# A change to a kernel

A Trainium2 kernel in raw Bass for eight cores. Each change is traced through the code before it is run; then its result is given, and at the end why.

## The inputs

From the reference program:

~~~python
D_MODEL = 1024
BATCH = 8
SEQ = 2048
DEPTH = 1
DEC_BATCH = 16
DEC_SEQ = 16
PAST_LEN = 2048
CHUNK = 64
RET_HEADS = 4
RET_DK = 128
RET_DV = 128
RET_THETA = 10000.0
RET_W = RET_HEADS * RET_DV
SWA_HEADS = 8
SWA_KV_HEADS = 2
SWA_HD = 64
SWA_REP = SWA_HEADS // SWA_KV_HEADS
SWA_WINDOW = 128
SWA_NB = SWA_WINDOW // CHUNK
SWA_ROT_DIM = SWA_HD // 4
SWA_THETA = 500000.0
SWA_W = SWA_HEADS * SWA_HD
MIX_W = RET_W + SWA_W
D_FF = 4 * D_MODEL
PROJ_SPLITS = (RET_HEADS * RET_DK, RET_HEADS * RET_DK, RET_W, RET_W, SWA_W, SWA_KV_HEADS * SWA_HD, SWA_KV_HEADS * SWA_HD)
PROJ_OFFSETS = tuple(int(o) for o in np.cumsum(PROJ_SPLITS)[:-1])
PROJ_W = int(sum(PROJ_SPLITS))
ALPHA = (2.0 * DEPTH) ** 0.25
BETA = (8.0 * DEPTH) ** -0.25
LN_EPS = 1e-5
GN_EPS = 1e-5
NEG_INF = -1e30
def setup_inputs(seed: int = 0) -> dict:
    key = jax.random.key(seed)
    ks = jax.random.split(key, 16)
    win = min(SWA_WINDOW, PAST_LEN)
    f32 = jnp.float32
    return {
        "x_prompt": jax.random.normal(ks[0], (BATCH, SEQ, D_MODEL), f32),
        "x_sample": jax.random.normal(ks[1], (DEC_BATCH, DEC_SEQ, D_MODEL), f32),
        "cache_swa_k": jax.random.normal(ks[2], (DEPTH, DEC_BATCH, win, SWA_KV_HEADS, SWA_HD), f32),
        "cache_swa_v": jax.random.normal(ks[3], (DEPTH, DEC_BATCH, win, SWA_KV_HEADS, SWA_HD), f32),
        "state_ret": 0.5 * jax.random.normal(ks[4], (DEPTH, DEC_BATCH, RET_HEADS, RET_DK, RET_DV), f32),
        "w_in": jax.random.normal(ks[5], (DEPTH, D_MODEL, PROJ_W), f32) * D_MODEL ** -0.5,
        "ret_gn_w": 1.0 + 0.02 * jax.random.normal(ks[6], (DEPTH, RET_W), f32),
        "swa_sinks": 0.5 * jax.random.normal(ks[7], (DEPTH, SWA_HEADS), f32),
        "w_out": jax.random.normal(ks[8], (DEPTH, MIX_W, D_MODEL), f32) * (MIX_W ** -0.5) * BETA,
        "ln1_w": 1.0 + 0.02 * jax.random.normal(ks[9], (DEPTH, D_MODEL), f32),
        "ln1_b": 0.02 * jax.random.normal(ks[10], (DEPTH, D_MODEL), f32),
        "w_up": jax.random.normal(ks[11], (DEPTH, D_MODEL, D_FF), f32) * D_MODEL ** -0.5,
        "w_down": jax.random.normal(ks[12], (DEPTH, D_FF, D_MODEL), f32) * (D_FF ** -0.5) * BETA,
        "ln2_w": 1.0 + 0.02 * jax.random.normal(ks[13], (DEPTH, D_MODEL), f32),
        "ln2_b": 0.02 * jax.random.normal(ks[14], (DEPTH, D_MODEL), f32),
    }
~~~

## The kernel

This version passes the check below. Parts that the changes do not touch are left out, as marked.

~~~python
import contextlib
import numpy as np
import concourse.bass as bass
import concourse.mybir as mybir
from concourse.bass_utils import run_bass_kernel_spmd
F32 = mybir.dt.float32
BF16 = mybir.dt.bfloat16
AF = mybir.ActivationFunctionType
ALU = mybir.AluOpType
AX = mybir.AxisListType
D = 1024
SEQ = 2048
NTP = 16
NT = 17
PROJ_W = 2816
D_FF = 4096
ALPHA = 2.0 ** 0.25
LN_EPS = 1e-5
GN_EPS = 1e-5
PAST = 2048
CT = {}
_off = 0
# ... lines 23 to 26 left out
NCT = _off
RTW = 216
def _lg():
    return np.log1p(-(2.0 ** (-5.0 - np.arange(4, dtype=np.float64))))
# ... lines 31 to 33 left out
    def put(name, arr):
        o, w = CT[name]
        arr = np.asarray(arr, np.float64)
        tab[:arr.shape[0], o:o + w] = arr.reshape(arr.shape[0], w)
# ... lines 38 to 69 left out
COLS = {"sq": (2048, 2560), "skv": (2560, 2816), "q": (0, 512), "k": (512, 1024), "v": (1024, 1536), "g": (1536, 2048)}
GROUPS = ("sq", "skv", "q", "k", "v", "g")
NGRP = len(GROUPS)
NS = NT
def tile_of(s):
    return NTP if s == 0 else s - 1
def rows_of(t):
    return 64 if t == NTP else 128
def chunk_index(s, cc):
    return 0 if s == 0 else 2 * s - 1 + cc
def chunks_of(s):
    return (0,) if s == 0 else (0, 1)
def key_chunks(s, cc):
    return min(3, 2 * (s - 1) + cc + 1)
def n_kv(s):
    return s + 2
BLK = [[0, 1, 2], [3, 4, 5], [6, 7, 8], [9, 10, 11], [12, 13, 14, 15]]
BCOL = [416, 384, 384, 384, 512]
NU = 20
def parts(u):
    return BLK[u % 5] + ([NTP] if u % 5 == 0 else [])
DN0 = [0]
for _u in range(NU):
    DN0.append(DN0[-1] + 2 * len(parts(_u)))
UNIT_SEQ = [("down", 0), ("up", 1)]
# ... lines 95 to 98 left out
BLOCK_OF = {t: b for b, tl in enumerate(BLK) for t in tl}
def y_index(t, u=None):
    return [x for v in range(15, 20) for x in parts(v)].index(t)
def build_nc():
    nc = bass.Bass("TRN2", target_bir_lowering=False)
    def din(name, shape):
        return nc.dram_tensor(name, list(shape), F32, kind="ExternalInput").ap()
    def dout(name, shape):
        return nc.dram_tensor(name, list(shape), F32, kind="ExternalOutput").ap()
# ... lines 108 to 134 left out
    with es:
        def sem(name):
            return es.enter_context(nc.semaphore(name))
        def sb(name, shape, dt, stack=None):
            return (stack or es).enter_context(nc.sbuf_tensor(name, list(shape), dt))
        WA = sb("WA", [128, 8 * PROJ_W], BF16)
        WIN0 = {"sq": 0, "skv": 4096, "q": 6144, "k": 10240, "v": 14336, "g": 18432}
        def w_in_sb(name):
            w = COLS[name][1] - COLS[name][0]
            return WA[:, WIN0[name]:WIN0[name] + 8 * w].rearrange("p (k e) -> p k e", k=8)
        WB = sb("WB", [128, 8192], BF16)
        Wo = WB[:, :].rearrange("p (k e) -> p k e", k=8)
        yacc = sb("yacc", [128, NT, D], F32)
        lnw_b = sb("lnw_b", [128, D], F32)
# ... lines 149 to 164 left out
        PB = [es.enter_context(nc.psum_tensor("pb%d" % i, [128, 512], F32)) for i in range(8)]
        def heads(ap, d=64):
            return ap.rearrange("p (h d) -> p h d", d=d)
        def h4(ap):
            return ap.rearrange("p (h n) -> p h n", h=4)
        es1 = contextlib.ExitStack()
        def sb1(name, shape, dt):
            return sb(name, shape, dt, es1)
# ... lines 173 to 178 left out
        def C(name, rows=128):
            o, w = CT[name]
            return ctab[0:rows, o:o + w]
# ... lines 182 to 197 left out
        S = sb1("S", [128, 4, 128], F32)
# ... lines 199 to 203 left out
        on = sb1("on", [128, 512], F32)
# ... lines 205 to 212 left out
        P = [sb1("P%d" % i, [128, 768], BF16) for i in range(2)]
        PT = [sb1("PT%d" % i, [128, 6, 128], BF16) for i in range(2)]
# ... lines 215 to 227 left out
        hr = [sb("hr%d" % i, [128, 512], BF16) for i in range(2)]
        hT = [sb("hT%d" % i, [128, 8, 512], BF16) for i in range(2)]
        x1T += [sb("x1T%d" % b, [128, 8, BCOL[b]], BF16) for b in range(1, 5)]
        wsp = sb("wsp", [128, 2048], BF16)
        d_ctab, d_gn, d_ln1, d_ln2, d_sink, d_xc = (sem(n) for n in ("d_ctab", "d_gn", "d_ln1", "d_ln2", "d_sink", "d_xc"))
        d_win = {n: sem("d_win_" + n) for n in GROUPS}
        d_wo = sem("d_wo")
        def pair(name):
            return [sem(name + "%d" % i) for i in range(2)]
        d_rtab, d_xb, d_xT, d_x, d_qkT, d_sq, d_PT, d_mr, d_ms, d_st, d_rets = (pair(n) for n in (
            "d_rtab", "d_xb", "d_xT", "d_x", "d_qkT", "d_sq", "d_PT", "d_mr", "d_ms", "d_st", "d_rets"))
        d_os, d_ck, d_ckT, d_cv, d_kvs, d_kvp, d_retp, d_y = (sem(n) for n in (
            "d_os", "d_ck", "d_ckT", "d_cv", "d_kvs", "d_kvp", "d_retp", "d_y"))
        d_wup = [[sem("d_wup%d_%d" % (i, k)) for k in range(4)] for i in range(2)]
        d_wdn = [[sem("d_wdn%d_%d" % (i, k)) for k in range(4)] for i in range(2)]
        d_x1T = pair("d_x1T")
        (g_xs0, g_init, g_sink, g_q, g_k, g_S, g_lve, g_lrs0, g_lrs, g_lnw, g_x1, g_ts, g_gve, g_grs, g_mix, g_qtm0, g_qtm, g_kS,
         g_os, g_hT, g_e1, g_e2, g_e3, g_rs2, g_w2) = (sem(n) for n in (
             "g_xs0", "g_init", "g_sink", "g_q", "g_k", "g_S", "g_lve", "g_lrs0", "g_lrs", "g_lnw", "g_x1", "g_ts", "g_gve", "g_grs",
             "g_mix", "g_qtm0", "g_qtm", "g_kS", "g_os", "g_hT", "g_e1", "g_e2", "g_e3", "g_rs2", "g_w2"))
        p_proj, p_sc, p_o, p_kv, p_ss, p_pv, p_op, p_up, p_dn = (sem(n) for n in (
            "p_proj", "p_sc", "p_o", "p_kv", "p_ss", "p_pv", "p_op", "p_up", "p_dn"))
        (a_gcol, a_wo, a_sq, a_V, a_kvf, a_v, a_th, a_Sb, a_ex, a_sexp, a_lnn, a_x1bf, a_hr, a_n2) = (sem(n) for n in (
            "a_gcol", "a_wo", "a_sq", "a_V", "a_kvf", "a_v", "a_th", "a_Sb", "a_ex", "a_sexp", "a_lnn", "a_x1bf",
            "a_hr", "a_n2"))
        (v_rq, v_rk, v_sr, v_sq, v_sk, v_skf, v_mx, v_nm, v_den, v_rden, v_pvn, v_mask, v_S, v_gst, v_gmv, v_gate, v_gn, v_oadd,
         v_lst, v_lmv, v_lst2, v_st2, v_w2, v_yadd, v_y) = (sem(n) for n in (
             "v_rq", "v_rk", "v_sr", "v_sq", "v_sk", "v_skf", "v_mx", "v_nm", "v_den", "v_rden", "v_pvn", "v_mask", "v_S", "v_gst",
             "v_gmv", "v_gate", "v_gn", "v_oadd", "v_lst", "v_lmv", "v_lst2", "v_st2", "v_w2", "v_yadd", "v_y"))
        s_ph2 = sem("s_ph2")
        BANK = {"sq": 0, "skv": 1, "q": 2, "k": 0, "v": 1, "g": 2}
        B_SC, B_O, B_SWA, B_PV = 3, 4, (5, 6), (7, 4)
        def n_x(s):
            return 16 * ((s + 1) // 2) if s % 2 else 32 + 16 * (s // 2)
        def n_ms(s):
            return 32 * ((s + 1) // 2) if s % 2 else 32 * (s // 2)
        def n_PT(s, cc):
            return 16 * (s + 1 if cc == 0 else s)
        def wup(bi, kc):
            if bi == 0:
                return WA[:, kc * 1024:(kc + 1) * 1024]
            if kc < 6:
                return WA[:, 16384 + kc * 1024:16384 + (kc + 1) * 1024]
            return wsp[:, (kc - 6) * 1024:(kc - 5) * 1024]
        def wdn(bi, fc):
            if bi == 0:
                return WA[:, 8192 + fc * 1024:8192 + (fc + 1) * 1024]
            return WB[:, fc * 1024:(fc + 1) * 1024]
        def up_bank(fc):
            return 2 + fc % 2
        def dn_bank(n):
            return 4 + n % 4
        def rows_y(t):
            return slice(64, 96) if t == NTP else slice(0, 128)
        def tensor_program(pe):
            def proj(s, name):
                R = rows_of(tile_of(s))
                c0, c1 = COLS[name]
                if s == 0:
                    pe.wait_ge(d_win[name], 16)
                for kc in range(8):
                    ins = pe.matmul(PB[BANK[name]][0:R, 0:c1 - c0], lhsT=xT[s % 2][:, kc, 0:R], rhs=w_in_sb(name)[:, kc, :],
                                    start=(kc == 0), stop=(kc == 7))
                ins.then_inc(p_proj, 1)
            def proj_sq(s):
                pe.wait_ge(d_xT[s % 2], 16 * (s // 2 + 1))
                if s >= 3:
                    pe.wait_ge(v_oadd, 2 * (s - 3) + 1)
                if s >= 1:
                    pe.wait_ge(v_rk, s)
                proj(s, "sq")
            def proj_skv(s):
                if s >= 3:
                    pe.wait_ge(v_oadd, 2 * (s - 3) + 2)
                if s >= 1:
                    pe.wait_ge(a_v, s)
                proj(s, "skv")
            def proj_q(s):
                if s >= 1:
                    pe.wait_ge(v_gate, s)
                proj(s, "q")
            def proj_k(s):
                pe.wait_ge(v_sq, s + 1)
                proj(s, "k")
            def proj_v(s):
                pe.wait_ge(v_sk, s + 1)
                proj(s, "v")
            def proj_g(s):
                pe.wait_ge(v_rq, s + 1)
                proj(s, "g")
            def ret_scores(s):
                R, p = rows_of(tile_of(s)), s % 2
                pe.wait_ge(d_qkT[p], 16 * (s // 2 + 1))
                if s >= 1:
                    pe.wait_ge(v_S, n_kv(s - 1))
                for h in range(4):
                    ins = pe.matmul(PB[B_SC][0:R, h * 128:h * 128 + R], lhsT=qkT[p][:, 4 + h, 0:R], rhs=qkT[p][:, h, 0:R],
                                    start=True, stop=True)
                ins.then_inc(p_sc, 1)
            def ret_outputs(s):
# ... lines 328 to 332 left out
                if s == 0:
                    pe.wait_ge(a_Sb, 2)
                    pe.wait_ge(g_qtm, 2)
                elif s >= 2:
                    pe.wait_ge(a_Sb, s + 1)
# ... lines 338 to 407 left out
            def out_proj(s):
                R, p = rows_of(tile_of(s)), s % 2
                pe.wait_ge(d_mr[p], 16 * (s // 2 + 1))
                if s == 0:
                    pe.wait_ge(a_wo, 8)
                    pe.wait_ge(g_os, 1)
                else:
                    pe.wait_ge(d_ms[p], n_ms(s))
                for hf in range(2):
# ... lines 417 to 420 left out
                    elif s >= 1:
                        pe.wait_ge(v_oadd, 2 * (s - 1) + hf + 1)
                    for kc in range(8):
                        if kc < 4:
# ... lines 425 to 439 left out
            def mlp_up(u):
                grp, b = u // 5, u % 5
                bi, use, ncol = grp % 2, 16 * (grp // 2 + 1), BCOL[b]
                if u == 0:
                    pe.wait_ge(v_gate, NS)
                    pe.wait_ge(v_S, n_kv(NS - 1))
                if grp == 0:
# ... lines 447 to 449 left out
                for fc in range(8):
                    n = 8 * u + fc
                    if n >= 2:
                        pe.wait_ge(a_hr, n - 1)
                    for kc in range(8):
                        if b == 0 and fc == 0 and kc % 2 == 0:
# ... lines 456 to 459 left out
            def mlp_down(u):
                grp, b = u // 5, u % 5
                bi, use = grp % 2, 16 * (grp // 2 + 1)
                for ti, t in enumerate(parts(u)):
                    for hf in range(2):
                        n = DN0[u] + 2 * ti + hf
                        if n >= 4:
                            pe.wait_ge(v_yadd, n - 3)
                        for fc in range(8):
                            if ti == 0 and hf == 0:
                                pe.wait_ge(g_hT, 8 * u + fc + 1)
                                if b == 0 and fc % 2 == 0:
                                    pe.wait_ge(d_wdn[bi][fc // 2], use)
                            lhsT = hT[u % 2][:, fc, 384:416] if t == NTP else hT[u % 2][:, fc, ti * 128:(ti + 1) * 128]
                            ins = pe.matmul(PB[dn_bank(n)][rows_y(t), :], lhsT=lhsT, rhs=wdn(bi, fc)[:, hf * 512:(hf + 1) * 512],
                                            start=(fc == 0), stop=(fc == 7))
                        ins.then_inc(p_dn, 1)
            for s in range(NS):
                nxt = s + 1 < NS
# ... lines 479 to 506 left out
        def scalar_program(act):
            def sq_copy(s):
                R = rows_of(tile_of(s))
                act.wait_ge(p_proj, NGRP * s + 1)
                if s >= 1:
                    act.wait_ge(d_sq[(s - 1) % 2], 48 * ((s - 1) // 2 + 1))
                act.copy(sqk_tm[0:R, 0:512].rearrange("p (r g d) -> p g r d", r=4, g=2),
                         PB[BANK["sq"]][0:R, :].rearrange("p (g r d) -> p g r d", g=2, r=4)).then_inc(a_sq, 1)
# ... lines 515 to 558 left out
            def sink_exp(s):
                w = 2 if s == 0 else 8
                act.wait_ge(g_ts, s + 1)
                act.activation(sexp[s % 2][:, 0:w], ts[:, 0:w], AF.Exp).then_inc(a_sexp, 1)
            def v_decay(s):
                R = rows_of(tile_of(s))
                dv = C("dv_s" if s == 0 else "dv", R)
                act.wait_ge(p_proj, NGRP * s + 5)
                if s >= 2:
                    act.wait_ge(p_kv, s)
                for h in range(4):
                    ins = act.activation(v2[s % 2][0:R, h * 128:(h + 1) * 128], PB[BANK["v"]][0:R, h * 128:(h + 1) * 128],
                                         AF.Copy, scale=dv[:, h:h + 1])
                ins.then_inc(a_v, 1)
            def gate_tanh(s):
                R = rows_of(tile_of(s))
                act.wait_ge(p_proj, NGRP * s + 6)
                if s >= 2:
                    act.wait_ge(v_gn, s - 1)
                act.activation(gw[s % 2][0:R, :], PB[BANK["g"]][0:R, :], AF.Tanh, scale=0.5).then_inc(a_th, 1)
            def state_cast(s):
                if s == 0:
                    for b in range(2):
                        act.wait_ge(d_st[b], 16)
                        act.copy(Sb_s[b][:, :, :], S_s[b][:, :, :]).then_inc(a_Sb, 1)
                elif s >= 2:
                    act.wait_ge(v_S, n_kv(s - 1))
                    act.wait_ge(p_o, s)
                    act.copy(Sb[:, :, :], S[:, :, :]).then_inc(a_Sb, 1)
            def ln_normalise(s):
                t = tile_of(s)
                R = rows_of(t)
                act.wait_ge(g_lrs, s + 1)
                act.activation(yacc[0:R, t, :], yacc[0:R, t, :], AF.Identity, bias=nmr[0:R, :], scale=lrs[0:R, :]).then_inc(a_lnn, 1)
            def scale_w_out():
                act.wait_ge(d_gn, 16)
                act.mul(gcol[:, :], gcol[:, :], 0.5 / ALPHA).then_inc(a_gcol, 1)
                act.wait_ge(a_gcol, 1)
                act.wait_ge(d_wo, 48)
                for kc in range(8):
                    if kc < 4:
                        act.activation(Wo[:, kc, :], yacc[:, 8 + kc, :], AF.Copy, scale=gcol[:, kc:kc + 1]).then_inc(a_wo, 1)
                    else:
                        act.mul(Wo[:, kc, :], yacc[:, 8 + kc, :], 1.0 / ALPHA).then_inc(a_wo, 1)
            def x1_cast(t):
                n, R = X1_ORDER.index(t), rows_of(t)
                act.wait_ge(g_x1, n + 1)
                if n >= 2:
                    act.wait_ge(d_x1T[n % 2], n_x(n - 2))
                act.copy(x1bf[n % 2][0:R, :], yacc[0:R, t, :]).then_inc(a_x1bf, 1)
            def relu(u, fc):
                n, ncol = 8 * u + fc, BCOL[u % 5]
                act.wait_ge(p_up, n + 1)
                if n >= 2:
                    act.wait_ge(g_hT, n - 1)
                act.activation(hr[n % 2][:, 0:ncol], PB[up_bank(fc)][:, 0:ncol], AF.Relu).then_inc(a_hr, 1)
            def y_normalise(u, ti):
                t = parts(u)[ti]
                rs = rows_y(t)
                act.wait_ge(g_rs2, (u - 15) + 1 if u < NU - 1 else 5 + ti)
                act.activation(yacc[rs, t, :], yacc[rs, t, :], AF.Identity, bias=nmr4[rs, ti:ti + 1],
                               scale=lrs4[rs, ti:ti + 1]).then_inc(a_n2, 1)
            act.wait_ge(d_ctab, 16)
            sq_copy(0)
# ... lines 623 to 661 left out
        def vector_program(dve):
            TT = dve.tensor_tensor
            n_sr = [0]
            def rope_sq(s):
                R, rtb = rows_of(tile_of(s)), rtab[s % 2]
                ps = PB[BANK["sq"]][0:R, :].rearrange("p (h d) -> p h d", d=64)[:, :, 0:16]
                dve.wait_ge(d_rtab[s % 2], 16 * (s // 2 + 1))
                dve.wait_ge(a_sq, s + 1)
                TT(srA[0:R, 0:8, :].rearrange("p h (two i) -> p h two i", two=2), ps.rearrange("p h (two i) -> p h two i", two=2),
                   rtb[0:R, 192:200].unsqueeze(1).unsqueeze(1).broadcast_to([R, 8, 2, 8]), op=ALU.mult)
                TT(srB[0:R, 0:8, :], ps, rtb[0:R, 200:216].unsqueeze(1).broadcast_to([R, 8, 16]), op=ALU.mult).then_inc(v_sr, 1)
                n_sr[0] += 1
                dve.wait_ge(v_sr, n_sr[0])
                out = sqk_tm[0:R, 0:512].rearrange("p (r g d) -> p g r d", r=4, g=2)
                A = srA[0:R, 0:8, :].rearrange("p (g r) i -> p g r i", g=2)
                B = srB[0:R, 0:8, :].rearrange("p (g r) i -> p g r i", g=2)
                TT(out[:, :, :, 0:8], A[:, :, :, 0:8], B[:, :, :, 8:16], op=ALU.add)
                TT(out[:, :, :, 8:16], A[:, :, :, 8:16], B[:, :, :, 0:8], op=ALU.add).then_inc(v_sq, 1)
            def rope_sk(s):
                R, rtb = rows_of(tile_of(s)), rtab[s % 2]
                ps = PB[BANK["skv"]][0:R, 0:128].rearrange("p (h d) -> p h d", d=64)[:, :, 0:16]
                dve.wait_ge(a_V, s + 1)
                if s in (0, NS - 1):
                    dve.wait_ge(a_kvf, 2 if s == 0 else 4)
                TT(srA[0:R, 8:10, :].rearrange("p h (two i) -> p h two i", two=2), ps.rearrange("p h (two i) -> p h two i", two=2),
                   rtb[0:R, 192:200].unsqueeze(1).unsqueeze(1).broadcast_to([R, 2, 2, 8]), op=ALU.mult)
                TT(srB[0:R, 8:10, :], ps, rtb[0:R, 200:216].unsqueeze(1).broadcast_to([R, 2, 16]), op=ALU.mult).then_inc(v_sr, 1)
                n_sr[0] += 1
                dve.wait_ge(v_sr, n_sr[0])
                A, B = srA[0:R, 8:10, :], srB[0:R, 8:10, :]
                out = heads(sqk_tm[0:R, 512:640])
                TT(out[:, :, 0:8], A[:, :, 0:8], B[:, :, 8:16], op=ALU.add)
                TT(out[:, :, 8:16], A[:, :, 8:16], B[:, :, 0:8], op=ALU.add).then_inc(v_sk, 1)
                if s in (0, NS - 1):
                    outf = heads(skf[0:R, :])
                    TT(outf[:, :, 0:8], A[:, :, 0:8], B[:, :, 8:16], op=ALU.add)
                    TT(outf[:, :, 8:16], A[:, :, 8:16], B[:, :, 0:8], op=ALU.add).then_inc(v_skf, 1)
            def rope_products(s, name, done):
                R, rtb = rows_of(tile_of(s)), rtab[s % 2]
                bank = PB[BANK[name]][0:R, :]
                TT(rA[0:R, :].rearrange("p (h i) -> p h i", i=64), bank.rearrange("p (h i) -> p h i", i=64),
                   rtb[0:R, 0:64].unsqueeze(1).broadcast_to([R, 8, 64]), op=ALU.mult)
                TT(h4(rB[0:R, :]), h4(bank), rtb[0:R, 64:192].unsqueeze(1).broadcast_to([R, 4, 128]), op=ALU.mult).then_inc(done, 1)
            def rope_q(s):
                if s == 0:
                    dve.wait_ge(d_rtab[0], 16)
                if s >= 1:
                    dve.wait_ge(g_k, s)
                dve.wait_ge(p_proj, NGRP * s + 3)
                rope_products(s, "q", v_rq)
            def rope_k(s):
                dve.wait_ge(g_q, s + 1)
                dve.wait_ge(p_proj, NGRP * s + 4)
                rope_products(s, "k", v_rk)
# ... lines 716 to 738 left out
                def slots(g):
                    return PB[B_PV[g]][:, 0:65 * n].rearrange("p (f e) -> p f e", e=65)
# ... lines 741 to 758 left out
            def ret_mask(s):
                R = rows_of(tile_of(s))
                dve.wait_ge(p_sc, s + 1)
                if s == 0:
                    dve.wait_ge(d_ctab, 16)
                else:
                    dve.wait_ge(p_o, s)
                cm = C("cm_s", 64).rearrange("p (h n) -> p h n", h=4) if s == 0 else h4(C("cm"))
                TT(scT[0:R, :, 0:R], h4(PB[B_SC][0:R, :])[:, :, 0:R], cm, op=ALU.mult).then_inc(v_mask, 1)
            def state_update(s):
                if s == 0:
# ... lines 770 to 781 left out
            def gn_stats(s):
                R = rows_of(tile_of(s))
                dve.wait_ge(p_o, s + 1)
                for h in range(4):
                    ins = dve.bn_stats(gst[0:R, h, :], PB[B_O][0:R, h * 128:(h + 1) * 128])
                ins.then_inc(v_gst, 1)
                dve.wait_ge(v_gst, s + 1)
                for h in range(4):
                    ins = dve.bn_aggr(gmv[0:R, h, :], gst[0:R, h, :])
                ins.then_inc(v_gmv, 1)
            def gate(s):
                R, p = rows_of(tile_of(s)), s % 2
                dve.wait_ge(a_th, s + 1)
                dve.scalar_tensor_tensor(gw[p][0:R, :], gw[p][0:R, :], 1.0, PB[BANK["g"]][0:R, :], op0=ALU.add,
                                         op1=ALU.mult).then_inc(v_gate, 1)
            def gn_gate(s):
                R, p = rows_of(tile_of(s)), s % 2
                dve.wait_ge(v_gmv, s + 1)
                dve.wait_ge(v_gate, s + 1)
                if s >= 1:
                    dve.wait_ge(g_mix, s)
                for h in range(4):
                    hs = slice(h * 128, (h + 1) * 128)
                    ins = dve.scalar_tensor_tensor(on[0:R, hs], PB[B_O][0:R, hs], gmv[0:R, h, 0:1], gw[p][0:R, hs],
                                                   op0=ALU.subtract, op1=ALU.mult)
                ins.then_inc(v_gn, 1)
            def residual(s):
                t = tile_of(s)
                R = rows_of(t)
                dve.wait_ge(d_x[s % 2], n_x(s))
                for hf in range(2):
                    dve.wait_ge(p_op, 2 * s + hf + 1)
                    ysl = yacc[0:R, t, hf * 512:(hf + 1) * 512]
                    TT(ysl, ysl, PB[hf][0:R, :], op=ALU.add).then_inc(v_oadd, 1)
                dve.wait_ge(v_oadd, 2 * s + 2)
                if s >= 1:
                    dve.wait_ge(g_lrs, s)
                ln_stats(s, yacc[:, t, :], R)
            def ln_stats(n, src, R):
                for hf in range(2):
                    ins = dve.bn_stats(lst[0:R, hf, :], src[0:R, hf * 512:(hf + 1) * 512])
                ins.then_inc(v_lst, 1)
                dve.wait_ge(v_lst, n + 1)
                dve.bn_aggr(lmv[0:R, :], lst[0:R, :, :]).then_inc(v_lmv, 1)
            def y_add(u, ti):
                t = parts(u)[ti]
                rs, b = rows_y(t), u % 5
                if u < 5:
                    dve.wait_ge(a_x1bf, X1_ORDER.index(t) + 1)
                    if t == NTP:
                        dve.wait_ge(d_xc, 32)
                for hf in range(2):
                    n = DN0[u] + 2 * ti + hf
                    dve.wait_ge(p_dn, n + 1)
                    if u >= 5:
                        dve.wait_ge(v_yadd, DN0[u - 5] + 2 * ti + hf + 1)
                    ysl = yacc[rs, t, hf * 512:(hf + 1) * 512]
                    if u < 5:
                        dve.scalar_tensor_tensor(ysl, ysl, ALPHA, PB[dn_bank(n)][rs, :], op0=ALU.mult, op1=ALU.add).then_inc(v_yadd, 1)
                    else:
                        TT(ysl, ysl, PB[dn_bank(n)][rs, :], op=ALU.add).then_inc(v_yadd, 1)
            def y_stats(u, ti):
                t = parts(u)[ti]
                rs, k = rows_y(t), y_index(t)
                dve.wait_ge(v_yadd, DN0[u] + 2 * ti + 2)
                if ti == 0 and u >= 16:
                    dve.wait_ge(g_rs2, u - 15)
                for hf in range(2):
                    ins = dve.bn_stats(lst4[rs, ti, hf, :], yacc[rs, t, hf * 512:(hf + 1) * 512])
                ins.then_inc(v_lst2, 1)
                dve.wait_ge(v_lst2, k + 1)
                dve.bn_aggr(lmv4[rs, ti, :], lst4[rs, ti, :, :]).then_inc(v_st2, 1)
            n_w2 = [0]
            def y_weight(u, ti):
                t = parts(u)[ti]
                rs = rows_y(t)
                dve.wait_ge(a_n2, y_index(t) + 1)
                dve.wait_ge(d_ln2, 32)
                TT(yacc[rs, t, :], yacc[rs, t, :], lnw_b[rs, :], op=ALU.mult).then_inc(v_w2, 1)
                n_w2[0] += 1
                dve.wait_ge(v_w2, n_w2[0])
            def y_bias(u, ti):
                t = parts(u)[ti]
                rs = rows_y(t)
                TT(yacc[rs, t, :], yacc[rs, t, :], lnb_b[rs, :], op=ALU.add).then_inc(v_y, 1)
            rope_sq(0)
            rope_sk(0)
            rope_q(0)
            rope_k(0)
            gate(0)
            dve.wait_ge(g_init, 1)
            for s in range(NS + 1):
# ... lines 874 to 891 left out
                    state_update(s)
                    gn_stats(s)
                if nxt:
                    gate(s + 1)
                if s < NS:
                    gn_gate(s)
                if s >= 1:
                    residual(s - 1)
            for kind, u in UNIT_SEQ:
                if kind == "up":
                    if u >= 17:
                        for ti in range(len(parts(u - 2))):
                            y_weight(u - 2, ti)
                            y_bias(u - 2, ti)
                elif u < NU - 1:
                    for ti in range(len(parts(u))):
                        y_add(u, ti)
                        if u >= 15:
                            y_stats(u, ti)
            for ti in range(4):
                y_add(NU - 1, ti)
                y_stats(NU - 1, ti)
                if ti < 3:
                    dve.wait_ge(g_w2, ti + 1)
                    y_bias(NU - 2, ti)
            for ti in range(4):
                if ti < 2:
                    dve.wait_ge(g_w2, 4 + ti)
                else:
                    y_weight(NU - 1, ti)
                y_bias(NU - 1, ti)
        def gpsimd_program(pool):
            TT = pool.tensor_tensor
            def load_xb(s):
                i = s % 2
                if s >= 2:
                    pool.wait_ge(d_xT[i], 16 * (s // 2))
                pool.dma_start(out=xb[i][:, :], in_=xp[(s - 1) * 128:s * 128, :]).then_inc(d_xb[i], 16)
            def load_w_in(name):
                c0, c1 = COLS[name]
                pool.dma_start(out=w_in_sb(name), in_=w_in[:, c0:c1].rearrange("(k p) e -> p k e", p=128)
                               ).then_inc(d_win[name], 16)
            def rope_add(s, name, off):
                R, p = rows_of(tile_of(s)), s % 2
                A, B = h4(rA[0:R, :]), h4(rB[0:R, :])
                out = h4(qk_tm[p][0:R, off:off + 512])
                TT(out[:, :, 0:64], A[:, :, 0:64], B[:, :, 64:128], op=ALU.add)
                return TT(out[:, :, 64:128], A[:, :, 64:128], B[:, :, 0:64], op=ALU.add)
            def rope_q(s):
                pool.wait_ge(v_rq, s + 1)
                if s >= 2:
                    pool.wait_ge(d_qkT[s % 2], 16 * (s // 2))
                    pool.wait_ge(p_kv, s)
                rope_add(s, "q", 0).then_inc(g_q, 1)
            def rope_k(s):
                pool.wait_ge(v_rk, s + 1)
                rope_add(s, "k", 512).then_inc(g_k, 1)
            def state_scale(s):
                if s == 0:
                    for b in range(2):
                        pool.wait_ge(a_Sb, b + 1)
                        TT(S_s[b][:, :, :], S_s[b][:, :, :], C("gc_s").unsqueeze(2).broadcast_to([128, 4, 128]),
                           op=ALU.mult).then_inc(g_S, 1)
                elif s >= 2:
                    pool.wait_ge(a_Sb, s + 1)
                    TT(S[:, :, :], S[:, :, :], C("gc").unsqueeze(2).broadcast_to([128, 4, 128]), op=ALU.mult).then_inc(g_S, 1)
            def ln_rstd(s):
                R = rows_of(tile_of(s))
                pool.wait_ge(v_lmv, s + 1)
                if s >= 1:
                    pool.wait_ge(a_lnn, s)
                TT(lve[0:R, :], lmv[0:R, 1:2], C("epsl", R), op=ALU.add).then_inc(g_lve, 1)
                pool.wait_ge(g_lve, s + 1)
                TT(lrs[0:R, :], lve[0:R, :], C("nhalf", R)[:, 0:1], op=ALU.pow).then_inc(g_lrs0, 1)
                pool.wait_ge(g_lrs0, s + 1)
                pool.tensor_scalar(nmr[0:R, :], lmv[0:R, 0:1], lrs[0:R, :], -1.0, op0=ALU.mult, op1=ALU.mult).then_inc(g_lrs, 1)
            def ln_weight(s):
                t = tile_of(s)
                R = rows_of(t)
                if s == 0:
                    pool.wait_ge(d_ln1, 32)
                pool.wait_ge(a_lnn, s + 1)
                TT(yacc[0:R, t, :], yacc[0:R, t, :], lnw_b[0:R, :], op=ALU.mult).then_inc(g_lnw, 1)
            def ln_bias(s):
                t = tile_of(s)
                R = rows_of(t)
                pool.wait_ge(g_lnw, s + 1)
                TT(yacc[0:R, t, :], yacc[0:R, t, :], lnb_b[0:R, :], op=ALU.add).then_inc(g_x1, 1)
            def sink_logits(s):
                ci = chunk_index(s, chunks_of(s)[-1])
                pool.wait_ge(v_nm, ci + 1)
                if s >= 1:
                    pool.wait_ge(a_sexp, s)
                if s == 0:
                    TT(ts[:, 0:2], nm[0][:, 0:2], nsink_s[:, :], op=ALU.subtract).then_inc(g_ts, 1)
                else:
                    TT(ts[:, :], nm[s % 2][:, :], nsink[:, :], op=ALU.subtract).then_inc(g_ts, 1)
            def gn_rstd(s):
                R = rows_of(tile_of(s))
                pool.wait_ge(v_gmv, s + 1)
                if s >= 1:
                    pool.wait_ge(g_mix, s)
                TT(gve[0:R, :], gmv[0:R, :, 1], C("epsg_s" if s == 0 else "epsg", R), op=ALU.add).then_inc(g_gve, 1)
                pool.wait_ge(g_gve, s + 1)
                TT(grs[0:R, :], gve[0:R, :], C("nhalf", R), op=ALU.pow).then_inc(g_grs, 1)
            def mix(s):
                R = rows_of(tile_of(s))
                pool.wait_ge(v_gn, s + 1)
                pool.wait_ge(g_grs, s + 1)
                if s >= 1:
                    pool.wait_ge(d_mr[(s - 1) % 2], 16 * ((s - 1) // 2 + 1))
                TT(h4(mix_tm[0:R, :]), h4(on[0:R, :]), grs[0:R, :].unsqueeze(2).broadcast_to([R, 4, 128]),
                   op=ALU.mult).then_inc(g_mix, 1)
            def sample_queries():
                pool.wait_ge(d_qkT[0], 16)
                for b in range(2):
                    pool.tensor_copy(qTm[b][:, :, b * 32:b * 32 + 16], qkT[0][:, 0:4, b * 32:b * 32 + 16]).then_inc(g_qtm, 1)
            def sample_keys():
                pool.wait_ge(d_sq[0], 48)
                pool.tensor_copy(kS[:, :, 128:144], skT[:, SEQ:SEQ + 64].rearrange("p (b q) -> p b q", b=2)[:, :, 0:16]
                                 ).then_inc(g_kS, 1)
            def sample_heads():
                pool.wait_ge(d_os, 16)
                pool.tensor_copy(swaT[0][:, 0:256].rearrange("p (r b q) -> p r b q", r=4, b=2)[:, :, :, 0:16],
                                 osT.rearrange("p (b r q) -> p r b q", b=2, r=4)).then_inc(g_os, 1)
            def load_up(grp, i):
                bi = grp % 2
                if bi == 0 or i < 3:
                    o = (0 if bi == 0 else 16384) + i * 2048
                    dst = WA[:, o:o + 2048]
                else:
                    dst = wsp[:, :]
                pool.dma_start(out=dst.rearrange("p (k e) -> p k e", k=2),
                               in_=w_up[i * 256:(i + 1) * 256, grp * 1024:(grp + 1) * 1024].rearrange("(k p) e -> p k e", p=128)
                               ).then_inc(d_wup[bi][i], 16)
            def load_down(grp, i):
                bi = grp % 2
                dst = WA[:, 8192 + i * 2048:10240 + i * 2048] if bi == 0 else WB[:, i * 2048:(i + 1) * 2048]
                r0 = grp * 1024 + i * 256
                pool.dma_start(out=dst.rearrange("p (k e) -> p k e", k=2),
                               in_=w_down[r0:r0 + 256, :].rearrange("(k p) e -> p k e", p=128)).then_inc(d_wdn[bi][i], 16)
            def first_weights(name):
                pool.wait_ge(p_proj, NGRP * (NS - 1) + GROUPS.index(name) + 1)
                if name == "sq":
                    load_up(0, 0)
                    load_up(0, 1)
                elif name == "skv":
                    load_up(0, 2)
                elif name == "q":
                    load_up(0, 3)
                    load_down(0, 0)
                elif name == "k":
                    load_down(0, 1)
                    load_down(0, 2)
                elif name == "v":
                    load_down(0, 3)
            pool.memset(xb[0][0:64, :], 0.0)
            pool.memset(yacc[0:64, NTP, :], 0.0).then_inc(g_xs0, 1)
            pool.wait_ge(g_xs0, 1)
            for b in range(2):
# ... lines 1052 to 1075 left out
            pool.wait_ge(d_sink, 32)
            pool.tensor_scalar(nsink[:, :], snk[:, :], -1.0, None, op0=ALU.mult).then_inc(g_sink, 1)
            pool.tensor_scalar(nsink_s[:, :], snk_s[:, :], -1.0, None, op0=ALU.mult).then_inc(g_sink, 1)
            pool.wait_ge(g_sink, 2)
            pool.wait_ge(d_ctab, 16)
# ... lines 1081 to 1108 left out
                    first_weights("k")
                if s >= 2:
                    ln_bias(s - 2)
                mix(s)
                if s == NS - 2:
                    first_weights("v")
            def square(u, fc):
                n, ncol = 8 * u + fc, BCOL[u % 5]
                pool.wait_ge(a_hr, n + 1)
                if fc == 0 and u >= 2:
                    pool.wait_ge(p_dn, DN0[u - 1])
                TT(hT[u % 2][:, fc, 0:ncol], hr[n % 2][:, 0:ncol], hr[n % 2][:, 0:ncol], op=ALU.mult).then_inc(g_hT, 1)
            n_e = [0]
            def y_rstd(c0, c1, n_st, n_norm):
                pool.wait_ge(v_st2, n_st)
                if n_norm:
                    pool.wait_ge(a_n2, n_norm)
                n_e[0] += 1
                pool.tensor_scalar(lve4[:, c0:c1], lmv4[:, c0:c1, 1], LN_EPS, None, op0=ALU.add).then_inc(g_e1, 1)
                pool.wait_ge(g_e1, n_e[0])
                TT(lrs4[:, c0:c1], lve4[:, c0:c1], nh4[:, c0:c1], op=ALU.pow).then_inc(g_e2, 1)
                pool.wait_ge(g_e2, n_e[0])
                TT(mrs4[:, c0:c1], lmv4[:, c0:c1, 0], lrs4[:, c0:c1], op=ALU.mult).then_inc(g_e3, 1)
                pool.wait_ge(g_e3, n_e[0])
                TT(nmr4[:, c0:c1], mrs4[:, c0:c1], neg4[:, c0:c1], op=ALU.mult).then_inc(g_rs2, 1)
            def y_weight(u, ti):
                t = parts(u)[ti]
                pool.wait_ge(a_n2, y_index(t) + 1)
                TT(yacc[:, t, :], yacc[:, t, :], lnw_b[:, :], op=ALU.mult).then_inc(g_w2, 1)
            def y_before(u):
                return sum(len(parts(v)) for v in range(15, u))
            ln_rstd(NS - 2)
            for fc in range(8):
                square(0, fc)
            ln_weight(NS - 2)
            ln_bias(NS - 2)
            ln_rstd(NS - 1)
            ln_weight(NS - 1)
            ln_bias(NS - 1)
            pool.wait_ge(s_ph2, 1)
            for i in range(4):
                load_up(1, i)
            for i in range(4):
                load_down(1, i)
            for u in range(1, NU):
                for fc in range(8):
                    square(u, fc)
                    if u in (6, 11):
                        grp = 2 if u == 6 else 3
                        if fc == 0:
                            pool.wait_ge(p_dn, DN0[u - 1])
                        if fc < 4:
                            load_up(grp, fc)
                        else:
                            load_down(grp, fc - 4)
                    if u >= 17 and fc == 0:
                        y_rstd(0, len(parts(u - 2)), y_before(u - 1), y_before(u - 2))
            y_rstd(0, 3, y_before(NU - 1), y_before(NU - 2))
            pool.wait_ge(d_ln2, 32)
            for ti in range(3):
                y_weight(NU - 2, ti)
            for ti in range(4):
                y_rstd(ti, ti + 1, y_before(NU - 1) + ti + 1, y_before(NU - 1))
                if ti < 2:
                    y_weight(NU - 1, ti)
        def sync_program(sp):
            def load_x(s):
                if s == 0:
                    sp.wait_ge(g_xs0, 1)
                    for b in range(2):
                        sp.dma_start(out=yacc[b * 32:b * 32 + 16, NTP, :], in_=xs[b]).then_inc(d_x[0], 16)
                else:
                    t = s - 1
                    if t in (6, 7):
                        sp.wait_ge(p_pv, 1)
                        sp.wait_ge(d_rets[1], 16)
                    if t >= 8:
                        sp.wait_ge(a_wo, 8)
                    sp.dma_start(out=yacc[:, t, :], in_=xp[t * 128:(t + 1) * 128, :]).then_inc(d_x[s % 2], 16)
            def load_rtab(s):
                if s >= 2:
                    sp.wait_ge(v_rk, s - 1)
                sp.dma_start(out=rtab[s % 2][:, :], in_=rtab_d[tile_of(s)]).then_inc(d_rtab[s % 2], 16)
            def x_transpose(s):
                R, i = rows_of(tile_of(s)), s % 2
                sp.wait_ge(d_xb[i], n_x(s))
                if s >= 2:
                    sp.wait_ge(p_proj, NGRP * (s - 1))
                sp.dma_start_transpose(out=xT[i][:, :, 0:R], in_=xb[i][0:R, :]).then_inc(d_xT[i], 16)
            def sq_transposes(s):
# ... lines 1199 to 1209 left out
                R = rows_of(t)
                sp.dma_start_transpose(out=skT[:, t * 128:t * 128 + R].unsqueeze(1), in_=sqk_tm[0:R, 512:640]).then_inc(d_sq[i], 16)
            def qk_transpose(s):
                R, i = rows_of(tile_of(s)), s % 2
                sp.wait_ge(g_k, s + 1)
                if s >= 2:
                    sp.wait_ge(p_o, s - 1)
                sp.dma_start_transpose(out=qkT[i][:, :, 0:R], in_=qk_tm[i][0:R, :]).then_inc(d_qkT[i], 16)
            def P_transpose(s, cc):
                sp.wait_ge(a_ex, chunk_index(s, cc) + 1)
                if s >= 1:
                    sp.wait_ge(p_pv, s)
                nb = 3 if s == 0 else 6
                sp.dma_start_transpose(out=PT[cc][:, 0:nb, :], in_=P[cc][:, 0:nb * 128]).then_inc(d_PT[cc], 16)
            def o_transposes(s):
# ... lines 1225 to 1229 left out
                if s == 1:
                    sp.wait_ge(g_os, 1)
                if s >= 2:
                    sp.wait_ge(p_op, 2 * (s - 1))
# ... lines 1234 to 1236 left out
            def mix_transpose(s):
                R, i = rows_of(tile_of(s)), s % 2
                sp.wait_ge(g_mix, s + 1)
                if s >= 2:
                    sp.wait_ge(p_op, 2 * (s - 1))
                sp.dma_start_transpose(out=mixT[i][:, :, 0:R], in_=mix_tm[0:R, :]).then_inc(d_mr[i], 16)
            def x1_transpose(t):
                n = X1_ORDER.index(t)
                sp.wait_ge(a_x1bf, n + 1)
                if t == NTP:
                    for b in range(2):
                        sp.dma_start_transpose(out=x1T[0][:, :, 384 + 16 * b:400 + 16 * b],
                                               in_=x1bf[n % 2][32 * b:32 * b + 16, :]).then_inc(d_x1T[n % 2], 16)
                        sp.dma_start(out=yacc[64 + 16 * b:80 + 16 * b, NTP, :],
                                     in_=yacc[32 * b:32 * b + 16, NTP, :]).then_inc(d_xc, 16)
                    return
                b = BLOCK_OF[t]
# ... lines 1254 to 1341 left out
_NC_CACHE = {}
# ... lines 1343 to 1371 left out
    rs = res.results
# ... lines 1373 to 1382 left out
~~~

## The check

Each version is built for the chip and then run in the instruction-level simulator with its race detector on. The run must end, and the outputs must be finite and agree with the reference within bounds. A version can fail by a data race, a semaphore race, a deadlock, NaN or inf, wrong values, a read of memory that it has not written, or a refusal by the build. The simulator fills memory that was never written with NaN and refuses most reads of bytes that still belong to an earlier tile.

## Change 1, to the kernel above

~~~diff
--- before.py
+++ after.py
@@ -242,18 +242,18 @@
         d_wdn = [[sem("d_wdn%d_%d" % (i, k)) for k in range(4)] for i in range(2)]
         d_x1T = pair("d_x1T")
         (g_xs0, g_init, g_sink, g_q, g_k, g_S, g_lve, g_lrs0, g_lrs, g_lnw, g_x1, g_ts, g_gve, g_grs, g_mix, g_qtm0, g_qtm, g_kS,
-         g_os, g_hT, g_e1, g_e2, g_e3, g_rs2, g_w2) = (sem(n) for n in (
+         g_os, g_e1, g_e2, g_e3, g_rs2, g_w2) = (sem(n) for n in (
              "g_xs0", "g_init", "g_sink", "g_q", "g_k", "g_S", "g_lve", "g_lrs0", "g_lrs", "g_lnw", "g_x1", "g_ts", "g_gve", "g_grs",
-             "g_mix", "g_qtm0", "g_qtm", "g_kS", "g_os", "g_hT", "g_e1", "g_e2", "g_e3", "g_rs2", "g_w2"))
+             "g_mix", "g_qtm0", "g_qtm", "g_kS", "g_os", "g_e1", "g_e2", "g_e3", "g_rs2", "g_w2"))
         p_proj, p_sc, p_o, p_kv, p_ss, p_pv, p_op, p_up, p_dn = (sem(n) for n in (
             "p_proj", "p_sc", "p_o", "p_kv", "p_ss", "p_pv", "p_op", "p_up", "p_dn"))
         (a_gcol, a_wo, a_sq, a_V, a_kvf, a_v, a_th, a_Sb, a_ex, a_sexp, a_lnn, a_x1bf, a_hr, a_n2) = (sem(n) for n in (
             "a_gcol", "a_wo", "a_sq", "a_V", "a_kvf", "a_v", "a_th", "a_Sb", "a_ex", "a_sexp", "a_lnn", "a_x1bf",
             "a_hr", "a_n2"))
         (v_rq, v_rk, v_sr, v_sq, v_sk, v_skf, v_mx, v_nm, v_den, v_rden, v_pvn, v_mask, v_S, v_gst, v_gmv, v_gate, v_gn, v_oadd,
-         v_lst, v_lmv, v_lst2, v_st2, v_w2, v_yadd, v_y) = (sem(n) for n in (
+         v_lst, v_lmv, v_lst2, v_st2, v_hT, v_yadd, v_y) = (sem(n) for n in (
              "v_rq", "v_rk", "v_sr", "v_sq", "v_sk", "v_skf", "v_mx", "v_nm", "v_den", "v_rden", "v_pvn", "v_mask", "v_S", "v_gst",
-             "v_gmv", "v_gate", "v_gn", "v_oadd", "v_lst", "v_lmv", "v_lst2", "v_st2", "v_w2", "v_yadd", "v_y"))
+             "v_gmv", "v_gate", "v_gn", "v_oadd", "v_lst", "v_lmv", "v_lst2", "v_st2", "v_hT", "v_yadd", "v_y"))
         s_ph2 = sem("s_ph2")
         BANK = {"sq": 0, "skv": 1, "q": 2, "k": 0, "v": 1, "g": 2}
         B_SC, B_O, B_SWA, B_PV = 3, 4, (5, 6), (7, 4)
@@ -467,7 +467,7 @@
                             pe.wait_ge(v_yadd, n - 3)
                         for fc in range(8):
                             if ti == 0 and hf == 0:
-                                pe.wait_ge(g_hT, 8 * u + fc + 1)
+                                pe.wait_ge(v_hT, 8 * u + fc + 1)
                                 if b == 0 and fc % 2 == 0:
                                     pe.wait_ge(d_wdn[bi][fc // 2], use)
                             lhsT = hT[u % 2][:, fc, 384:416] if t == NTP else hT[u % 2][:, fc, ti * 128:(ti + 1) * 128]
@@ -610,7 +610,7 @@
                 n, ncol = 8 * u + fc, BCOL[u % 5]
                 act.wait_ge(p_up, n + 1)
                 if n >= 2:
-                    act.wait_ge(g_hT, n - 1)
+                    act.wait_ge(v_hT, n - 1)
                 act.activation(hr[n % 2][:, 0:ncol], PB[up_bank(fc)][:, 0:ncol], AF.Relu).then_inc(a_hr, 1)
             def y_normalise(u, ti):
                 t = parts(u)[ti]
@@ -823,6 +823,12 @@
                 ins.then_inc(v_lst, 1)
                 dve.wait_ge(v_lst, n + 1)
                 dve.bn_aggr(lmv[0:R, :], lst[0:R, :, :]).then_inc(v_lmv, 1)
+            def square(u, fc):
+                n, ncol = 8 * u + fc, BCOL[u % 5]
+                dve.wait_ge(a_hr, n + 1)
+                if fc == 0 and u >= 2:
+                    dve.wait_ge(p_dn, DN0[u - 1])
+                TT(hT[u % 2][:, fc, 0:ncol], hr[n % 2][:, 0:ncol], hr[n % 2][:, 0:ncol], op=ALU.mult).then_inc(v_hT, 1)
             def y_add(u, ti):
                 t = parts(u)[ti]
                 rs, b = rows_y(t), u % 5
@@ -851,18 +857,10 @@
                 ins.then_inc(v_lst2, 1)
                 dve.wait_ge(v_lst2, k + 1)
                 dve.bn_aggr(lmv4[rs, ti, :], lst4[rs, ti, :, :]).then_inc(v_st2, 1)
-            n_w2 = [0]
-            def y_weight(u, ti):
-                t = parts(u)[ti]
-                rs = rows_y(t)
-                dve.wait_ge(a_n2, y_index(t) + 1)
-                dve.wait_ge(d_ln2, 32)
-                TT(yacc[rs, t, :], yacc[rs, t, :], lnw_b[rs, :], op=ALU.mult).then_inc(v_w2, 1)
-                n_w2[0] += 1
-                dve.wait_ge(v_w2, n_w2[0])
             def y_bias(u, ti):
                 t = parts(u)[ti]
                 rs = rows_y(t)
+                dve.wait_ge(g_w2, y_index(t) + 1)
                 TT(yacc[rs, t, :], yacc[rs, t, :], lnb_b[rs, :], op=ALU.add).then_inc(v_y, 1)
             rope_sq(0)
             rope_sk(0)
@@ -895,30 +893,29 @@
                     gate(s + 1)
                 if s < NS:
                     gn_gate(s)
+                if s == NS - 1:
+                    for fc in range(8):
+                        square(0, fc)
                 if s >= 1:
                     residual(s - 1)
             for kind, u in UNIT_SEQ:
                 if kind == "up":
-                    if u >= 17:
-                        for ti in range(len(parts(u - 2))):
-                            y_weight(u - 2, ti)
-                            y_bias(u - 2, ti)
+                    for fc in range(8):
+                        square(u, fc)
                 elif u < NU - 1:
                     for ti in range(len(parts(u))):
                         y_add(u, ti)
                         if u >= 15:
                             y_stats(u, ti)
+                    if u >= 16:
+                        for ti in range(len(parts(u - 1))):
+                            y_bias(u - 1, ti)
             for ti in range(4):
                 y_add(NU - 1, ti)
                 y_stats(NU - 1, ti)
                 if ti < 3:
-                    dve.wait_ge(g_w2, ti + 1)
                     y_bias(NU - 2, ti)
             for ti in range(4):
-                if ti < 2:
-                    dve.wait_ge(g_w2, 4 + ti)
-                else:
-                    y_weight(NU - 1, ti)
                 y_bias(NU - 1, ti)
         def gpsimd_program(pool):
             TT = pool.tensor_tensor
@@ -1112,12 +1109,6 @@
                 mix(s)
                 if s == NS - 2:
                     first_weights("v")
-            def square(u, fc):
-                n, ncol = 8 * u + fc, BCOL[u % 5]
-                pool.wait_ge(a_hr, n + 1)
-                if fc == 0 and u >= 2:
-                    pool.wait_ge(p_dn, DN0[u - 1])
-                TT(hT[u % 2][:, fc, 0:ncol], hr[n % 2][:, 0:ncol], hr[n % 2][:, 0:ncol], op=ALU.mult).then_inc(g_hT, 1)
             n_e = [0]
             def y_rstd(c0, c1, n_st, n_norm):
                 pool.wait_ge(v_st2, n_st)
@@ -1133,13 +1124,16 @@
                 TT(nmr4[:, c0:c1], mrs4[:, c0:c1], neg4[:, c0:c1], op=ALU.mult).then_inc(g_rs2, 1)
             def y_weight(u, ti):
                 t = parts(u)[ti]
+                rs = rows_y(t)
                 pool.wait_ge(a_n2, y_index(t) + 1)
-                TT(yacc[:, t, :], yacc[:, t, :], lnw_b[:, :], op=ALU.mult).then_inc(g_w2, 1)
+                if t == NTP:
+                    pool.wait_ge(g_w2, y_index(t))
+                TT(yacc[rs, t, :], yacc[rs, t, :], lnw_b[rs, :], op=ALU.mult).then_inc(g_w2, 1)
+                if t == NTP:
+                    pool.wait_ge(g_w2, y_index(t) + 1)
             def y_before(u):
                 return sum(len(parts(v)) for v in range(15, u))
             ln_rstd(NS - 2)
-            for fc in range(8):
-                square(0, fc)
             ln_weight(NS - 2)
             ln_bias(NS - 2)
             ln_rstd(NS - 1)
@@ -1150,27 +1144,21 @@
                 load_up(1, i)
             for i in range(4):
                 load_down(1, i)
-            for u in range(1, NU):
-                for fc in range(8):
-                    square(u, fc)
-                    if u in (6, 11):
-                        grp = 2 if u == 6 else 3
-                        if fc == 0:
-                            pool.wait_ge(p_dn, DN0[u - 1])
-                        if fc < 4:
-                            load_up(grp, fc)
-                        else:
-                            load_down(grp, fc - 4)
-                    if u >= 17 and fc == 0:
-                        y_rstd(0, len(parts(u - 2)), y_before(u - 1), y_before(u - 2))
-            y_rstd(0, 3, y_before(NU - 1), y_before(NU - 2))
+            for u in (6, 11):
+                grp = 2 if u == 6 else 3
+                pool.wait_ge(p_dn, DN0[u - 1])
+                for i in range(4):
+                    load_up(grp, i)
+                for i in range(4):
+                    load_down(grp, i)
             pool.wait_ge(d_ln2, 32)
-            for ti in range(3):
-                y_weight(NU - 2, ti)
+            for u in range(15, NU - 1):
+                y_rstd(0, len(parts(u)), y_before(u + 1), y_before(u))
+                for ti in range(len(parts(u))):
+                    y_weight(u, ti)
             for ti in range(4):
                 y_rstd(ti, ti + 1, y_before(NU - 1) + ti + 1, y_before(NU - 1))
-                if ti < 2:
-                    y_weight(NU - 1, ti)
+                y_weight(NU - 1, ti)
         def sync_program(sp):
             def load_x(s):
                 if s == 0:
~~~

### Trace

1. Hunks in order.
- Semaphores: `g_hT` and `v_w2` go, `v_hT` comes.
- `mlp_down` and `relu` wait on `v_hT` instead of `g_hT`.
- `square` moves to the Vector program with the same operands (`hr`, `hT`).
- Vector `y_weight` goes. `y_bias` gains `dve.wait_ge(g_w2, y_index(t) + 1)`.
- Vector loops: `square(0, fc)` runs at `s == NS - 1` between `gn_gate(16)` and `residual(15)`, `square(u, fc)` at each "up", and `y_bias(u - 1)` after "down" u for u >= 16. The tail is simplified.
- Pool: `square` goes. `y_weight` works on `rows_y(t)` with waits around tile 16. Weight loads of groups 2 and 3 come straight after their `p_dn` wait, then rstd and weight per unit 15..19.

2. Names. `g_hT` had two printed waits and one increment, all changed. `v_w2` was used only in the removed function. One semaphore fewer is held.

3. `v_hT` counts. `square(u, fc)` is increment 8u+fc+1. First trip: `square(0,0)` gives 1, and PE waits for 1 at fc=0. Relu n=2 waits for 1, which frees `hr[0]`. Middle: u=7, fc=3 gives 60, and PE waits for 8*7+3+1=60. Last: u=19, fc=7 gives 160. Vector queues are FIFO, so the counts mean what they meant on Pool.

4. Operands of the moved square: bf16 SBUF, both inputs the same slice, so both start in quadrant 0. The Trainium skill's page on VectorE reports a hang for two SBUF inputs that start in different quadrants, and that one does not arise here. `hT` reuse keeps its wait: at u=2, p_dn >= DN0[1]=8, after down 0; at u=19, p_dn >= DN0[18], after down 17.

5. Does Vector close a cycle in phase 2? Before "up" u+1 it has issued the `y_add` of the preceding downs, so PE's `v_yadd` waits for those can be met. `square(u+1)` needs relu(u+1), then PE up u+1. PE and ACT orders are partly left out; if they walk UNIT_SEQ too, Vector follows the same order. `y_bias(u-1)` now sits in down u. The old code had Vector wait for normalise(u-2) at "up" u, before `y_add(u-1)`, so ACT had to reach normalise(u-2) without needing later Vector work. The new wait for that unit comes later, after the squares of u. No cycle appears.

6. Unit counts: units 15..19 have 4, 3, 3, 3, 4 tiles. New `y_rstd` calls: u=15 waits v_st2 >= 4; u=16 waits v_st2 >= 7 and a_n2 >= 4; u=17 waits 10 and 7; u=18 waits 13 and 10. These give g_rs2 = 1..4, and unit 19 gives 5..8. `y_normalise` waits 1..4, then 5+ti. Agreement holds. `y_stats(17)` wants g_rs2 >= 2: Pool must first finish `y_weight(15)`, needing normalise(15), which wants only g_rs2 = 1. That is reachable.

7. `g_w2` counts: Pool runs `y_weight` in `y_index` order, 1 to 17. Could tile 16 on rows 64..95 signal before the previous full-height multiply? Cores 4 and 5 alone hold that work, and the Trainium skill's GPSIMD page says consecutive Pool instructions are no barrier between cores. The two added waits close it: `g_w2 >= 3` before and `>= 4` after.

8. `lnw_b`/`lnb_b`: the removed Vector wait was `d_ln2, 32`. Pool now waits for it before the first `y_rstd`, and `y_bias` waits on `g_w2`, so both readers stay ordered. `lrs4`/`nmr4` are rewritten only after the previous unit's a_n2. `lmv4` is rewritten only after `y_stats`'s g_rs2 wait. The `y_bias` order 15, 16, 17, 18, 19 is the old one, so `v_y` keeps its meaning.

9. Weight loads. Pool waits p_dn >= DN0[5] before group 2: down 4 has finished, and up 4 precedes it on PE. WA columns 0..16383 are free. Group 3 waits DN0[10] for buffer 1. The old `square` interleaving added no needed wait.

10. The removed Pool position of square(0) came after `ln_rstd(NS - 2)`, that is after v_lmv = 16. What did that order? `hT` may share bytes with closed phase-1 buffers; the layout is left out. Square(0) still follows `a_hr`, so relu, PE's up 0 and all PE work before that. `mlp_up(0)` waits v_gate = 17 and `v_S` for s=16. A phase-1 buffer read late by Pool, such as `on` in `mix(16)`, would be exposed only if `hT[0]` covered it. `on` is allocated after many others, but the printed lines show no overlap either way.

11. Square(1) formerly followed Pool's `s_ph2` wait. Now it follows `y_add(0)`, `residual(16)` and relu(1). PE up 1 needs the later x1 blocks; those waits are left out, so this stays a small open point.

12. Does square(0) before `residual(15)` deadlock? `residual(15)` feeds v_oadd 31, which `out_proj(16)` waits for, and v_lmv 16, which `ln_rstd(15)` and then `ln_normalise(15)` need. Trouble needs up 0 behind `out_proj(16)` on PE, or relu(0) behind `ln_normalise(15)` on ACT. The old Pool order forces out_proj(15) ahead of the bulk of up 0, since the squares waited for v_lmv 16. On PE, `mlp_up` at u=0 waits explicitly for v_gate 17 and `v_S`. If out_proj(16) came first, its v_oadd 31 would already imply both, because `residual(15)` follows gate(16) and state_update(16) on Vector. That suggests up 0 stands before out_proj(16).

13. The ACT side: the place of relu(0) is in lines left out. Old Pool order, `ln_rstd(15)`, squares, `ln_weight(15)`, allows relu(0) on either side of `ln_normalise(15)`. No printed line shows the cycle, so no fault can be claimed.

14. Tail: Vector does `y_add(19,ti)`, `y_stats(19,ti)`, `y_bias(18,ti)`. The last waits g_w2 = 11+ti, which needs rstd(18) on v_st2 13, complete before unit 19. `y_rstd(19,0)` waits v_st2 14 and a_n2 13. Vector's `y_stats(19,0)` precedes `y_bias(18,0)`, and Pool does not need `y_bias`. The last loop waits g_w2 14..17, all issued by Pool.

15. Weighing: counts, buffer reuse and the tail agree. The riskiest new access is square(0)'s write of `hT[0]` before `residual(15)`, ordered by `dve.wait_ge(a_hr, n + 1)`. A deadlock there, should ACT place `ln_normalise(15)` ahead of relu(0), is the main remaining risk, with a race on shared bytes after it. The forecast is a pass.

Verdict before the run: it passes the check (chance of passing: 68 in 100).

### Result

The version passed the check. It also gave the right result on a Trainium2 chip.

## Why change 1 passed

A near version failed with a data race:

~~~text
RaceCondition: Serialization hazard (Pool instruction with Q7 core 4 reading SBUF partitions 64-79 then Pool instruction with Q7 core 0 reading SBUF partitions 64-79): the earlier instruction is Pool instruction #328 and engine Pool is only synchronized with Pool instructions through #325 when the current instruction issues; two Q7 cores both reading, or both writing, the same 16 SBUF partitions at the same time can corrupt data and hang the Pool engine (seen on trn2 hardware). Make the Pool engine wait for the earlier instruction's completion before it issues the current one.
Earlier instruction:
[cut]
~~~

From that version to this one:

~~~diff
--- before.py
+++ after.py
@@ -1127,5 +1127,9 @@
                 rs = rows_y(t)
                 pool.wait_ge(a_n2, y_index(t) + 1)
+                if t == NTP:
+                    pool.wait_ge(g_w2, y_index(t))
                 TT(yacc[rs, t, :], yacc[rs, t, :], lnw_b[rs, :], op=ALU.mult).then_inc(g_w2, 1)
+                if t == NTP:
+                    pool.wait_ge(g_w2, y_index(t) + 1)
             def y_before(u):
                 return sum(len(parts(v)) for v in range(15, u))
~~~

Unit 15 has tiles 0, 1, 2 and 16, and tile 16 works on rows 64 to 95. The change hands its multiply from Vector to Pool. In the kernel before, Pool's `y_weight` served only units 18 and 19 at full height, so Pool never mixed start partitions there.

The deciding rule comes from the message. In a Pool compute instruction the cores count from the operand's start partition, which fits the two core numbers it gives for partitions 64-79. A start at 64 gives rows 64 to 79 to core 0, while a full-height instruction gives them to core 4. Two cores reading the same 16 partitions together can corrupt data or hang Pool.

The near version lacks both waits and fails exactly there: core 4, then core 0, on partitions 64-79, with Pool synchronized only through #325 while #328 is still open. The current instruction is tile 16's multiply: core 0 reaches rows 64 to 79 only from a start at 64, and no other printed Pool compute instruction starts there. #328 is likely tile 2's multiply; the message as printed does not name it.

With `y_index(16)` = 3, `pool.wait_ge(g_w2, y_index(t))` waits for 3, so tiles 0 to 2 are finished. `pool.wait_ge(g_w2, y_index(t) + 1)` waits for 4, so tile 16 ends before the full-height `y_rstd` of unit 16. That call's own waits, v_st2 at 7 and a_n2 at 4, do not cover tile 16's multiply. The near run stopped at the first side; the second wait alone missing is not run.

The trace in hindsight. The forecast was right. Step 7 decided it by finding both waits and their values 3 and 4, but its reason is wrong. Step 7, "Cores 4 and 5 alone hold that work": tile 16 starts at partition 64, so cores 0 and 1 do it, while 4 and 5 do those rows in the full-height multiplies. It asked about signal order, not two cores on one partition group. The other printed counts recount correctly.

Steps 5 and 10 to 13 rested on left-out lines; step 12's placing of up 0 was a guess. The pass settles their deadlock and overlap doubts for the simulator, and the chip run gave the right result. Step 15 put the main risk there, away from tile 16.

To carry over. When a Pool instruction on a partition subrange joins full-height ones, recount its Q7 cores from the operand's start partition, and check for a completion wait on both sides wherever different cores reach the same 16 partitions.
